# A change to a kernel

A Trainium2 kernel in raw Bass. Each change is traced through the code before it is run; then its result is given, and at the end why.

## The inputs

From the reference program:

~~~python
D_MODEL = 1024
BATCH = 1
SEQ = 512
DEPTH = 1
D_MIX = 2 * D_MODEL
D_ATT = D_MIX // 2
ATT_HEAD_DIM = 64
ATT_HEADS = D_ATT // ATT_HEAD_DIM
ATT_STEPS = 128
DILATIONS = (1, 4, 16)
D_SSM = D_MIX - D_ATT
SSM_HEAD_DIM = 64
SSM_HEADS = D_SSM // SSM_HEAD_DIM
SSM_GROUPS = 2
SSM_STATE = 128
CONV_WIDTH = 4
CHUNK = 128
D_CONV = D_SSM + 2 * SSM_GROUPS * SSM_STATE
D_IN_PROJ = 4 * D_ATT + D_SSM + D_CONV + SSM_HEADS
SPLITS = (D_ATT, 2 * D_ATT, 3 * D_ATT, 4 * D_ATT, 4 * D_ATT + D_SSM, 4 * D_ATT + D_SSM + D_CONV)
NORM_EPS = 1e-5
N_MIXERS = 2
EPS = 1e-6
GDN_QK_HEADS = 8
GDN_V_HEADS = 16
GDN_HEAD_DIM = 128
GDN_CONV = 4
GDN_CHUNK = 64
GDN_QK_W = GDN_QK_HEADS * GDN_HEAD_DIM
GDN_V_W = GDN_V_HEADS * GDN_HEAD_DIM
GDN_CONV_W = 2 * GDN_QK_W + GDN_V_W
GDN_IN = GDN_CONV_W + GDN_V_W + 2 * GDN_V_HEADS
NSA_HEADS = 16
NSA_GROUPS = 4
NSA_HPG = NSA_HEADS // NSA_GROUPS
NSA_HEAD_DIM = 64
NSA_CMP_LEN = 32
NSA_CMP_STRIDE = 16
NSA_SLC_LEN = 64
NSA_TOP_K = 8
def setup_inputs(seed=0):
    out = dict(first_inputs(seed))
    for name, value in second_inputs(seed + 1).items():
        if name != "x":
            out[name + "_2"] = value
    return out
def setup_inputs(seed=0):
    import zlib
    import numpy as np
    out = dict(_drawn_inputs(seed))
    spreads = {}
    factors = {'conv_b': 3.586, 'ada_b_2': 5.19, 'gdn_norm_w_2': 3.151}
    for name, (base, spread) in spreads.items():
        noise = np.random.default_rng([zlib.crc32(name.encode()), seed]).standard_normal(out[name].shape)
        drawn = base * np.exp(spread * noise) if base else spread * noise
        out[name] = jnp.asarray(drawn.astype(out[name].dtype))
    for name, factor in factors.items():
        out[name] = (out[name] * factor).astype(out[name].dtype)
    return out
~~~

## The kernel

This version passes the check below. Parts that the changes do not touch are left out, as marked.

~~~python
from contextlib import ExitStack
import numpy as np
import concourse.bass as bass
from concourse import mybir
F32 = mybir.dt.float32
F32R = mybir.dt.float32r
ALU = mybir.AluOpType
ACT = mybir.ActivationFunctionType
P = 128
SEQ, D_MODEL = 512, 1024
TT = SEQ // P
KT = D_MODEL // P
HALF = KT // 2
COLS = 512
ATT_HEADS, HD = 16, 64
SSM_HEADS, SSM_GROUPS = 16, 2
HPG = SSM_HEADS // SSM_GROUPS
D_CONV1 = 1536
CT1 = D_CONV1 // P
CONV = 4
COL_XBC = 5120
COL_DT = 6656
QK_SCALE = HD ** -0.5
S_OFF = {2: 0, 0: 384, 3: 512, 1: 1024}
S_LEN = 1280
EPS1 = 1e-5
QK_HEADS, V_HEADS = 8, 16
D_CONV2 = 4096
D_Z2 = V_HEADS * P
MOD_COLS = 1536
EPS2 = 1e-6
ALPHA = 2.0 ** 0.25
def attention_bias():
# ... lines 34 to 37 left out
    bias = (-slopes[:, None, None] * dist + log_count) / QK_SCALE
# ... lines 39 to 42 left out
IDENT, UPPER, BELOW, ONES = range(4)
# ... lines 44 to 49 left out
class Phase(ExitStack):
# ... lines 51 to 54 left out
    def sb(self, name, shape, dt=F32):
        return self.enter_context(self.nc.sbuf_tensor(f"{self.name}_{name}", shape, dt))
    def psum(self, name, shape, dt=F32):
        return self.enter_context(self.nc.psum_tensor(f"{self.name}_{name}", shape, dt))
    def sem(self, name):
        s = self.enter_context(self.nc.semaphore(f"{self.name}_{name}"))
        Phase.used.append(s.num)
        return s
# ... lines 63 to 74 left out
    def __init__(self, eng, sem, base=0):
        self.eng, self.sem, self.n, self.base = eng, sem, 0, base
# ... lines 77 to 80 left out
    def wait(self, n=None):
# ... lines 82 to 86 left out
def build(nc, a):
    ctx = ExitStack()
    with ctx:
        def sb(name, shape, dt=F32, c=ctx):
            return c.enter_context(nc.sbuf_tensor(name, shape, dt))
        masks = sb("masks", [P, 4, P])
        small = sb("small", [P, 16 * 5])
        cond = sb("cond", [P, KT])
        resid = sb("resid", [P, TT, D_MODEL])
        modc = sb("modc", [P, 3 * KT])
        row_f = sb("row_f", [P, TT])
        att_f = sb("att_f", [P, TT])
        wba = sb("wba", [P, KT, 2 * V_HEADS])
# ... lines 100 to 118 stand in the diff
def spare_buffers(resid):
    spare = resid[:].rearrange("p t d -> p (t d)")
    pre = spare[:, 0:2 * (CONV - 1 + SEQ)].rearrange("p (j t) -> p j t", j=2)
    acc = spare[:, 2048:2048 + 2 * SEQ].rearrange("p (j t) -> p j t", j=2)
# ... lines 123 to 128 stand in the diff
        self.pre_ready = sem("pre_ready")
        self.taps_done = sem("taps_done")
        self.conv_done = sem("conv_done")
        self.tap_step = sem("tap_step")
    def read_and_silu(self, act, b, par, pair, dst, banks_free):
        nc = self.nc
        tiles = [2 * pair + j for j in range(2)]
        for e in tiles:
# ... lines 137 to 139 left out
        if pair:
            act.wait_ge(self.pre_ready, b * 4 + 4)
            act.sem_inc(banks_free, 1)
        for e in tiles:
            act.wait_ge(self.taps_done, b * 4 + (e + 3))
            if self.bias:
                ins = nc.scalar.activation(dst[:, e, :], self.acc[:, e % 2, :], ACT.Silu,
                                           bias=self.cw[:, 4 * b + e, CONV:CONV + 1])
# ... lines 148 to 150 left out
    def sum_taps(self, dve, b, pair):
        nc = self.nc
        tiles = [2 * pair + j for j in range(2)]
        step, step_of = 6 * pair, {}
        for k in range(CONV):
            for e in tiles:
                tap = self.cw[:, 4 * b + e, k:k + 1]
                src = self.pre[:, e % 2, k:k + SEQ]
                acc = self.acc[:, e % 2, :]
# ... lines 160 to 173 left out
class WeightStream:
    def __init__(self, nc, sem, sb, raw, ahead, projection):
        self.nc, self.raw, self.ahead, self.ahead_count = nc, raw, ahead, 16 * projection
# ... lines 177 to 181 left out
        self.units_used = sem("units_used")
    @staticmethod
    def load_ahead(sp, ahead, to, w, order=(0, 1)):
        for s in order:
            sp.dma_start(to[s], w[:, HALF * s:HALF * (s + 1), 0:COLS]).then_inc(ahead[s], 16)
    def load(self, sp, s, n, src):
        sp.wait_ge(self.lo_ready, n * 2 + (s + 1))
        sp.dma_start(self.raw[s][:], src).then_inc(self.landed[s], 16)
    def round(self, act, s, n):
        if isinstance(n, int) and n == 0:
            act.wait_ge(self.ahead[s], self.ahead_count)
        else:
            act.wait_ge(self.landed[s], n * 16)
        act.wait_ge(self.units_used, n * 2 + (s + 1))
        self.nc.scalar.activation(self.hi[s][:], self.raw[s][:], ACT.Copy).then_inc(self.hi_ready, 1)
# ... lines 197 to 202 left out
    def channels(self, pe, n, par, banks, x_hi, x_lo, banks_free):
        pe.wait_ge(banks_free, n + 1)
        for s in range(2):
# ... lines 206 to 212 left out
            mm.then_inc(self.units_used, 1)
    def tokens(self, pe, n, par, banks, x_hi, x_lo, banks_free):
        pe.wait_ge(banks_free, n + 1)
        for s in range(2):
            self.wait_unit(pe, s, n)
            for t in range(TT):
                for kk in range(HALF):
                    k = HALF * s + kk
                    rows = slice(t * P, (t + 1) * P)
                    mm = three_products(self.nc, banks[:, 4 * par + t, :], x_hi[:, k, rows], x_lo[:, k, rows],
                                        self.hi[s][:, kk, :], self.lo[s][:, kk, :], k == 0, k == KT - 1)
            mm.then_inc(self.units_used, 1)
# ... lines 225 to 230 left out
class StepSizes:
    def __init__(self, nc, sb, sem, soft, raw, bias_row, a_log_row, n_heads, dt, adt):
        self.nc, self.raw, self.bias_row, self.a_log_row, self.dt, self.adt = nc, raw, bias_row, a_log_row, dt, adt
        self.shape = [P, TT, n_heads]
# ... lines 235 to 246 left out
    def exponentials(self, act):
        act.wait_ge(self.abs_ok, 1)
        self.nc.scalar.activation(self.soft[:, 2], self.soft[:, 1], ACT.Exp, scale=-1.0).then_inc(self.exp_ok, 1)
        self.nc.scalar.activation(self.a_exp[:], self.a_log_row, ACT.Exp).then_inc(self.exp_ok, 1)
    def finish(self, dve):
        nc, own = self.nc, self.own
        x, _, u, z, z2, q = (self.soft[:, n] for n in range(6))
# ... lines 254 to 264 left out
        for c in reversed(series[:-1]):
            own.wait()
            own.did(nc.vector.scalar_tensor_tensor(out=q, in0=q, scalar=c, in1=z2, op0=ALU.add, op1=ALU.mult))
        own.wait()
        own.did(nc.vector.scalar_tensor_tensor(out=q, in0=q, scalar=1.0, in1=z, op0=ALU.add, op1=ALU.mult))
        own.wait()
        own.did(nc.vector.tensor_scalar(q, q, 2.0, None, ALU.mult))
        own.wait()
        own.did(nc.vector.scalar_tensor_tensor(out=self.dt, in0=x, scalar=0.0, in1=q, op0=ALU.max, op1=ALU.add))
        own.wait()
# ... lines 275 to 281 stand in the diff
    N_X = B_QK + B_V
    N_Z = N_X + B_X
    ctx = Phase(nc, "projections1")
    with ctx:
        sb, sem = ctx.sb, ctx.sem
        w = WeightStream(nc, sem, sb, raw, ahead, 1)
        x_hi = sb("x_hi", [P, KT, SEQ], F32R)
        x_lo = sb("x_lo", [P, KT, SEQ], F32R)
# ... lines 290 to 297 left out
        pre, acc, soft, rows = spare_buffers(resid)
        ps = ctx.psum("ps1", [P, 8, COLS], F32)
        banks_free = sem("banks_free")
        consts_in = sem("consts_in")
        cond_ok = sem("cond_ok")
        x_in = [sem(f"x_in{i}") for i in range(XP)]
        wdt_in = sem("wdt_in")
        x_hi_ok = sem("x_hi_ok")
        x_lo_ok = sem("x_lo_ok")
        dt_split = sem("dt_split")
# ... lines 308 to 313 stand in the diff
        block = ctx.enter_context(nc.Block())
        @block.sync
        def _(sp):
            for i in range(XP):
                sp.dma_start(x_st[:, KP * i:KP * (i + 1), :], xT[:, KP * i:KP * (i + 1), :]).then_inc(x_in[i], 16)
                if i == 0:
                    with nc.allow_non_contiguous_dma(reason="16 columns of w_in"):
                        sp.dma_start(wdt[:], w_in[:, :, COL_DT:COL_DT + SSM_HEADS]).then_inc(wdt_in, 16)
            def load(n, col):
                for s in range(2):
                    w.load(sp, s, n, w_in[:, HALF * s:HALF * (s + 1), bass.ds(col, COLS)])
            w.load_ahead(sp, ahead, [r[:] for r in raw], w_in)
            sp.dma_start(masks[:], a["masks"]).then_inc(consts_in, 16)
            sp.dma_start(small[:], a["small"].partition_broadcast(P)).then_inc(consts_in, 16)
            sp.dma_start(cw[:], a["conv1"]).then_inc(consts_in, 16)
            sp.dma_start(cond[:], a["c"]).then_inc(consts_in, 16)
            with nc.sync.Fori(1, B_QK + B_V) as n:
                load(n, n * COLS)
            with nc.sync.Fori(0, B_X) as j:
# ... lines 333 to 338 stand in the diff
                ks = slice(KP * i, KP * (i + 1))
                act.wait_ge(x_in[i], 16)
                nc.scalar.activation(x_hi[:, ks, :], x_st[:, ks, :], ACT.Copy).then_inc(x_hi_ok, 1)
                if i == 0:
                    act.wait_ge(wdt_in, 16)
                    nc.scalar.activation(wdt_hi[:], wdt[:], ACT.Copy).then_inc(dt_split, 1)
# ... lines 345 to 347 left out
            def read_out(n, par, dst, func):
                act.wait_ge(w.units_used, n * 2 + 4)
                nc.scalar.activation(dst, ps[:, 4 * par:4 * par + 4, :], func).then_inc(banks_free, 1)
            w.round(act, 0, 0)
            act.wait_ge(dt_made, 1)
            nc.scalar.activation(rows[0:SSM_HEADS, :], ps[0:SSM_HEADS, 7, :], ACT.Copy).then_inc(dt_out, 1)
# ... lines 354 to 358 left out
            act.sem_inc(banks_free, 1)
            act.wait_ge(consts_in, 64)
            nc.scalar.activation(cond[:], cond[:], ACT.Silu).then_inc(cond_ok, 1)
            with nc.scalar.Fori(0, B_QK // 2) as i:
                for par in range(2):
                    round_block(i * 2 + (par + 1))
                    read_out(i * 2 + par, par, qk[:, bass.ds((i * 2 + par) * 4, 4), :], ACT.Copy)
# ... lines 366 to 372 stand in the diff
                n = N_X + b
                round_block(n + 1)
                act.wait_ge(w.units_used, 2 * n + 4)
                for pair in range(2):
                    conv.read_and_silu(act, b, n % 2, pair, xbc[:, 4 * b:4 * b + 4, :], banks_free)
            with nc.scalar.Fori(0, B_Z // 2 - 1) as i:
# ... lines 379 to 388 stand in the diff
            for i in range(XP):
                ks = slice(KP * i, KP * (i + 1))
                dve.wait_ge(x_hi_ok, i + 1)
                nc.vector.tensor_tensor(x_lo[:, ks, :], x_st[:, ks, :], x_hi[:, ks, :], ALU.subtract)\
# ... lines 393 to 399 left out
            nc.vector.memset(pre, 0.0).then_inc(zeroed, 1)
            for s in range(2):
                w.rest(nc.vector, dve, s, 1)
            dve.wait_ge(dt_out, 2)
            dve.wait_ge(consts_in, 64)
            steps.start(dve)
# ... lines 406 to 412 stand in the diff
                    w.rest(nc.vector, dve, s, N_X + 1 + b)
                for pair in range(2):
                    conv.sum_taps(dve, b, pair)
            with nc.vector.Fori(N_Z + 1, N_Z + B_Z) as n:
                for s in range(2):
                    w.rest(nc.vector, dve, s, n)
        @block.tensor
        def _(pe):
            pe.sem_inc(w.units_used, 2)
            pe.sem_inc(banks_free, 1)
# ... lines 423 to 431 left out
            for t in range(TT):
                tr = nc.tensor.transpose(ps[:, 6, t * SSM_HEADS:(t + 1) * SSM_HEADS], rows[0:SSM_HEADS, t * P:(t + 1) * P],
                                         masks[0:SSM_HEADS, IDENT, 0:SSM_HEADS])
            tr.then_inc(dt_made, 1)
            with nc.tensor.Fori(0, B_QK // 2) as i:
                for par in range(2):
                    w.channels(pe, i * 2 + par, par, ps, x_hi, x_lo, banks_free)
            for par in range(2):
                w.tokens(pe, B_QK + par, par, ps, x_hi, x_lo, banks_free)
            for b in range(B_X):
                w.channels(pe, N_X + b, (N_X + b) % 2, ps, x_hi, x_lo, banks_free)
# ... lines 443 to 659 stand in the diff
        sb, sem = ctx.sb, ctx.sem
        G, GW = SSM_GROUPS, HPG * HD
        ident, upper, below, ones = (masks[:, m, :] for m in (IDENT, UPPER, BELOW, ONES))
        decays = sb("decays", [P, 3, TT, SSM_HEADS])
        stage = sb("stage", [P, G, 6, P])
        c_st = sb("c_st", [P, G, P])
        steps_in = sb("steps_in", [P, G, HPG, P])
        E = sb("E", [P, G, HPG, P])
# ... lines 668 to 682 left out
        junk = sb("junk", [P, D_MODEL])
# ... lines 684 to 702 left out
        gate, gate_a = sem("gate"), sem("gate_a")
# ... lines 704 to 708 left out
        block = ctx.enter_context(nc.Block())
# ... lines 710 to 712 left out
        def _(sp):
            def stage_ab(c, g):
                at = bass.ds(c * P, P)
                sp.dma_start(stage[:, g, 0:4, :], xbc[:, 4 * g:4 * g + 4, at]).then_inc(ab_in[g], 16)
                sp.dma_start(stage[:, g, 4:6, :], xbc[:, 8 + g:12:2, at]).then_inc(ab_in[g], 16)
            def stage_c(c, g):
                sp.dma_start(c_st[:, g, :], xbc[:, 10 + g, bass.ds(c * P, P)]).then_inc(c_in[g], 16)
            for g in range(G):
                stage_ab(0, g)
                stage_c(0, g)
            WeightStream.load_ahead(sp, ahead, [r[:] for r in raw], a["w_out"][0].rearrange("(k p) c -> p k c", p=P))
            with nc.sync.Fori(1, TT) as c:
                for g in range(G):
                    sp.wait_ge(cb_made, c * 2 + (g - 1))
                    stage_ab(c, g)
                    sp.wait_ge(yo_made, c * 2 + (g - 1))
                    stage_c(c, g)
        @block.tensor
        def _(pe):
# ... lines 732 to 738 left out
            pe.sem_inc(seg_made, G)
            def ahead(c, g):
                pe.wait_ge(ab_in[g], c * 32 + 32)
                pe.wait_ge(xs_out, c * 2 + (g + 1))
                for t in range(4):
                    tr = nc.tensor.transpose(ps_x[:, 2 * t:2 * t + 2, :].rearrange("p a b -> p (a b)"),
                                             stage[:, g, t, :], ident)
                tr.then_inc(xs_turned, 1)
# ... lines 747 to 787 left out
        def _(act):
            act.wait_ge(sums_ok, 1)
            nc.scalar.activation(decays[:].rearrange("p n c h -> p n (c h)"), ps_c[:, 0:3, 0:TT * SSM_HEADS],
                                 ACT.Exp).then_inc(decays_ok, 1)
            act.wait_ge(decays_ok, 1)
            act.sem_inc(xs_out, 1)
            act.sem_inc(b_out, 1)
            act.sem_inc(e_ok, 1)
            act.sem_inc(att_sq, 1)
            with nc.scalar.Fori(0, TT) as c:
                for g in range(G):
# ... lines 799 to 801 left out
                    nc.scalar.activation(xs_tok[:, g], ps_x[:], ACT.Copy).then_inc(xs_out, 1)
                    act.wait_ge(cb_made, c * 2 + (g + 1))
                    act.wait_ge(st_made, c * 2 + (g + 1))
                    nc.scalar.activation(b_tok[:, g, :], ps_c[:, 0, :], ACT.Copy).then_inc(b_out, 1)
                    act.wait_ge(seg_made, c * 2 + (g + 3))
                    act.wait_ge(m_ok, c * 2 + (g + 1))
# ... lines 808 to 818 stand in the diff
            nc.vector.memset(state[:], 0.0).then_inc(st_step, 1)
            dve.sem_inc(cb_ok, 1)
            dve.sem_inc(m_ok, G)
            dve.sem_inc(xdt_ok, G)
            dve.sem_inc(y_step, 7)
            dve.sem_inc(st_step, 3)
            dve.wait_ge(decays_ok, 1)
            def chunk_heads(values, c, g):
                return values[:, bass.ds(c, 1), g * HPG:(g + 1) * HPG].rearrange("p c h -> p (c h)")
            def ahead(c, g):
# ... lines 829 to 840 left out
            def outputs(c, g, last=False):
# ... lines 842 to 849 left out
                own_half = ps_yd[:].rearrange("p h c -> p (h c)").rearrange("p (q j c) -> p q j c", j=4, c=HD)[:, :, 0:4:3, :]
                nc.vector.tensor_tensor(y[:, g].rearrange("p (q j) c -> p q j c", j=2),
                                        own_half, y[:, g].rearrange("p (q j) c -> p q j c", j=2), ALU.add)\
                    .then_inc(y_step, 1)
                if not last:
                    dve.wait_ge(st_made, c * 2 + (g + 3))
                    dve.wait_ge(st_step, c * 4 + (2 * g + 5))
                    nc.vector.tensor_tensor(state[:, g], ps_st[:], state[:, g], ALU.add).then_inc(st_step, 1)
# ... lines 858 to 864 stand in the diff
            with nc.vector.Fori(0, TT - 1) as c:
                ahead(c, 1)
                outputs(c, 0)
                ahead(c + 1, 0)
                outputs(c, 1)
            ahead(TT - 1, 1)
            outputs(TT - 1, 0, last=True)
            outputs(TT - 1, 1, last=True)
        @block.gpsimd
        def _(pool):
            pool.sem_inc(xskip_ok, G)
            pool.sem_inc(xdte_ok, G)
            pool.wait_ge(decays_ok, 1)
            def step(c, g):
                heads = slice(g * HPG, (g + 1) * HPG)
                pool.wait_ge(seg_made, c * 2 + (g + 1))
                pool.sem_inc(gate, 1)
# ... lines 882 to 887 left out
                pool.sem_inc(gate, 1)
# ... lines 889 to 892 left out
                pool.sem_inc(gate, 1)
# ... lines 894 to 901 left out
            nc.gpsimd.tensor_scalar(att_f[:], att_f[:], 1.0 / D_MODEL, EPS1, ALU.mult, ALU.add).then_inc(att_step, 1)
            pool.wait_ge(att_step, 2)
            nc.gpsimd.tensor_tensor(att_f[:], att_f[:], half_neg[:], ALU.pow).then_inc(att_step, 1)
def output_projection(nc, a, ahead, wba, wba_in, raw, masks, resid, row_f, tokens, w_out, modc):
# ... lines 906 to 911 left out
    ctx = Phase(nc, "output1")
    with ctx:
        sb, sem = ctx.sb, ctx.sem
        ident = masks[:, IDENT, :]
        w = WeightStream(nc, sem, sb, raw, ahead, 2)
# ... lines 917 to 921 left out
        junk = sb("junk", [P, D_MODEL])
# ... lines 923 to 933 left out
        ps_t = ctx.psum("ps_t", [P, 4, COLS], F32)
# ... lines 935 to 941 left out
        turned = sem("turned")
# ... lines 943 to 949 left out
        block = ctx.enter_context(nc.Block())
        @block.sync
        def _(sp):
            def load_unit(u):
                half, j = divmod(u, UNITS)
                src = w_v[:, HALF * j:HALF * (j + 1), half * COLS:(half + 1) * COLS]
                sp.wait_ge(w.lo_ready, u - 1)
                sp.dma_start(raw[u % 2][:], src).then_inc(w.landed[u % 2], 16)
            sp.dma_start(m_g[:], a["mix_g"]).then_inc(m_g_in, 16)
            sp.dma_start(mod_acc[:], resid[:].rearrange("p t d -> p (t d)")[:, 0:3 * D_MODEL]).then_inc(mod_in, 16)
            sp.dma_start(mod_b[:], a["ada_b"]).then_inc(mod_in, 16)
            sp.wait_ge(mod_in, 32)
            sp.dma_start(resid[:], a["x"].rearrange("(t p) d -> p t d", p=P)).then_inc(x_in, 16)
            sp.dma_start(row_g[:], a["ln_g"].partition_broadcast(P)).then_inc(consts_in, 16)
            sp.dma_start(row_b[:], a["ln_b"].partition_broadcast(P)).then_inc(consts_in, 16)
            for u in range(2, NH * UNITS):
                load_unit(u)
            with nc.allow_non_contiguous_dma(reason="32 columns"):
                sp.dma_start(wba[:], w_next[:, :, D_CONV2 + D_Z2:]).then_inc(wba_in, 16)
            for s in range(2):
                sp.wait_ge(w.lo_ready, NH * UNITS - 1 + s)
                w.load_ahead(sp, ahead, [r[:] for r in raw], w_next, (s,))
        TURNS = (8, 4, 4)
        @block.tensor
        def _(pe):
            pe.sem_inc(w.units_used, 2)
            done = 0
            def turn(n):
                nonlocal done
                for e in range(done, done + n):
                    if e >= MT // 2:
                        pe.wait_ge(scaled, TT)
                    if e >= 4:
                        pe.wait_ge(m_lo_ok, e - 3)
                    for t in range(TT):
                        tr = nc.tensor.transpose(ps_t[:, e % 4, t * P:(t + 1) * P], tokens[:, t, e * P:(e + 1) * P], ident)
                    tr.then_inc(turned, 1)
                done += n
            turn(TURNS[0])
            for half in range(NH):
                for j in range(UNITS):
# ... lines 991 to 995 left out
                    for t in range(TT):
                        if half and j == 0:
                            pe.wait_ge(added, (half - 1) * TT + t + 1)
                        for kk in range(HALF):
                            k = HALF * j + kk
                            rows = slice(t * P, (t + 1) * P)
# ... lines 1002 to 1014 left out
        def _(act):
# ... lines 1016 to 1024 left out
            for t in range(TT):
                if t:
                    act.wait_ge(sum_ok, t)
                nc.scalar.activation(junk[:], tokens[:, t, D_MODEL:], ACT.Square,
                                     accum_out=sumsq[:, t:t + 1]).then_inc(sum_ok, 1)
# ... lines 1030 to 1043 left out
        def _(pool):
# ... lines 1045 to 1135 left out
def second_mixer(nc, a, ahead, wba, wba_in, raw, masks, resid, row_f, modc, small, z):
    w_in = a["gdn_w_in"][0].rearrange("(k p) c -> p k c", p=P)
    w_out = a["gdn_w_out"][0].rearrange("(k p) c -> p k c", p=P)
    kept = a["qkv"]
    B_CONV, B_Z, N_BA = D_CONV2 // COLS, D_Z2 // COLS, 2 * V_HEADS
    NB, HB = 2, 4
    ctx = Phase(nc, "mixer2")
    with ctx:
        sb, sem = ctx.sb, ctx.sem
        ident, upper, below, ones = (masks[:, m, :] for m in (IDENT, UPPER, BELOW, ONES))
# ... lines 1146 to 1179 left out
        half = sb("half", [P, 2, HB * TT])
        sums = sb("sums", [P, 2, 2, TT])
        ms = sb("ms", [P, 2, TT])
        rs = sb("rs", [P, 2, 2, TT])
        pre, acc, soft, rows = spare_buffers(resid)
# ... lines 1185 to 1198 left out
        qt = sb("qt", [P, 2, P])
        S = sb("S", [P, 2, P])
        junk = sb("junk", [P, 2, P])
# ... lines 1202 to 1215 left out
        steps, E = es[:, 0], es[:, 1]
# ... lines 1217 to 1227 left out
        ps = ctx.psum("ps", [P, 8, COLS])
# ... lines 1229 to 1239 left out
        banks_free = sem("banks_free")
# ... lines 1241 to 1244 left out
        zeroed = sem("zeroed")
# ... lines 1246 to 1256 left out
        turned = sem("turned")
# ... lines 1258 to 1301 left out
        OUT_UNITS = ((0, 0, 0, 0), (1, 0, 4, 0), (0, 0, 0, 1), (1, 1, 4, 1),
# ... lines 1303 to 1305 left out
        block = ctx.enter_context(nc.Block())
        def out_count(v, place):
            return sum(OUT_UNITS[n][place] == OUT_UNITS[v][place] for n in range(v + 1))
# ... lines 1309 to 1332 left out
            def load(n):
                for s in range(2):
                    w.load(sp, s, n, w_in[:, HALF * s:HALF * (s + 1), n * COLS:(n + 1) * COLS])
# ... lines 1336 to 1342 left out
            def stage_v(i, j):
                tile = 2 * QK_HEADS + i * (2 * HB) + 2 * j
                sp.dma_start(vst, kept[tile:tile + 2].rearrange("e p t -> p e t")).then_inc(vst_in, 16)
# ... lines 1346 to 2239 left out
            def finish(i, j):
                dve.wait_ge(rs_ok, at(i, 1, j, 1))
                if i == 0 and j == 0:
                    dve.wait_ge(zp_out, TT * B_Z)
                for h in range(2):
                    for c in range(TT):
                        at_z = i * (2 * HB * P) + (2 * j + h) * P
                        zz = z[:, c, at_z:at_z + P]
                        nc.vector.scalar_tensor_tensor(out=zz, in0=O[j % 2][:, h, c, :], scalar=rs[:, j % 2, h, c:c + 1],
                                                       in1=zz, op0=ALU.mult, op1=ALU.mult).then_inc(z_ok, 1)
# ... lines 2250 to 2378 left out
~~~

## The check

Each version is built for the chip and then run in the instruction-level simulator with its race detector on. The run must end, and the outputs must be finite and agree with the reference within bounds. A version can fail by a data race, a semaphore race, a deadlock, NaN or inf, wrong values, a read of memory that it has not written, or a refusal by the build. The simulator fills memory that was never written with NaN and refuses most reads of bytes that still belong to an earlier tile.

## Change 1, to the kernel above

~~~diff
--- before.py
+++ after.py
@@ -100,19 +100,21 @@
         wba_in = ctx.enter_context(nc.semaphore("wba_in"))
         raw = [sb(f"raw{i}", [P, HALF, COLS]) for i in range(2)]
         ahead = [ctx.enter_context(nc.semaphore(f"ahead{i}")) for i in range(2)]
+        bias_in = [ctx.enter_context(nc.semaphore(f"bias_in{i}")) for i in range(4)]
         pool_dmas = [ctx.enter_context(nc.semaphore(f"pool_dma{i}")) for i in range(2)]
         with ExitStack() as first:
-            tok = sb("tok", [P, TT, 3 * 1024], c=first)
+            tok = sb("tok", [P, TT, 2 * D_MODEL], c=first)
             with ExitStack() as scans:
                 xbc = sb("xbc", [P, CT1, SEQ], c=scans)
                 dt = sb("dt", [P, TT, SSM_HEADS], c=scans)
                 adt = sb("adt", [P, TT, SSM_HEADS], c=scans)
                 with ExitStack() as heads:
                     qk = sb("qk", [P, 16, SEQ], c=heads)
-                    projections1(nc, a, ahead, raw, masks, small, cond, resid, qk, tok, xbc, dt, adt)
-                    attention(nc, a, resid, raw, masks, cond, qk, tok, pool_dmas)
+                    vals = sb("vals", [P, TT, ATT_HEADS, HD + 1], c=heads)
+                    projections1(nc, a, ahead, raw, masks, small, cond, resid, qk, vals, tok, xbc, dt, adt, bias_in)
+                    attention(nc, a, resid, raw, masks, cond, qk, vals, tok, bias_in, pool_dmas)
                 ssd(nc, a, ahead, raw, att_f, masks, small, tok, xbc, dt, adt)
-            output_projection(nc, a, ahead, wba, wba_in, raw, masks, resid, row_f, tok[:, :, 1024:], a["w_out"], modc)
+            output_projection(nc, a, ahead, wba, wba_in, raw, masks, resid, row_f, tok, a["w_out"], modc)
         with ExitStack() as second:
             z = sb("z", [P, TT, D_Z2], c=second)
             second_mixer(nc, a, ahead, wba, wba_in, raw, masks, resid, row_f, modc, small, z)
@@ -123,6 +125,9 @@
     soft = spare[:, 3072:3072 + 6 * TT * SSM_HEADS].rearrange("p (n t h) -> p n t h", n=6, t=TT)
     rows = spare[:, 3456:3456 + SEQ]
     return pre, acc, soft, rows
+def early_bias(resid):
+    spare = resid[:].rearrange("p t d -> p (t d)")
+    return [spare[:, 3 * D_MODEL + SEQ * i:3 * D_MODEL + SEQ * (i + 1)] for i in range(2)]
 class ConvStream:
     def __init__(self, nc, sem, pre, acc, cw, banks, bias):
         self.nc, self.pre, self.acc, self.cw, self.banks, self.bias = nc, pre, acc, cw, banks, bias
@@ -275,7 +280,7 @@
         return nc.vector.scalar_tensor_tensor(out=self.adt, in0=self.dt, scalar=-1.0,
                                               in1=self.a_exp[:].unsqueeze(1).broadcast_to(self.shape),
                                               op0=ALU.mult, op1=ALU.mult)
-def projections1(nc, a, ahead, raw, masks, small, cond, resid, qk, tok, xbc, dt, adt):
+def projections1(nc, a, ahead, raw, masks, small, cond, resid, qk, vals, tok, xbc, dt, adt, bias_in):
     w_in = a["w_in"][0].rearrange("(k p) c -> p k c", p=P)
     xT = a["xT"].rearrange("(k p) t -> p k t", p=P)
     B_QK, B_V, B_X, B_Z = 4, 2, D_CONV1 // COLS, 4
@@ -308,6 +313,8 @@
         dt_made = sem("dt_made")
         dt_out = sem("dt_out")
         zeroed = sem("zeroed")
+        ones_ok = sem("ones_ok")
+        sizes_ok = sem("sizes_ok")
         conv = ConvStream(nc, sem, pre, acc, cw, ps, True)
         steps = StepSizes(nc, sb, sem, soft, dt_raw[:], small[:, 0:SSM_HEADS], small[:, SSM_HEADS:2 * SSM_HEADS], SSM_HEADS,
                           dt[:], adt[:])
@@ -333,6 +340,9 @@
                 load(j + N_X, j * COLS + COL_XBC)
             with nc.sync.Fori(0, B_Z) as j:
                 load(j + N_Z, j * COLS + (B_QK + B_V) * COLS)
+            sp.wait_ge(sizes_ok, 1)
+            for h, to in enumerate(early_bias(resid)):
+                sp.dma_start(to, a["att_bias"][h]).then_inc(bias_in[h], 16)
         @block.scalar
         def _(act):
             for i in range(XP):
@@ -366,7 +376,12 @@
             steps.exponentials(act)
             for par in range(2):
                 round_block(B_QK + par + 1)
-                read_out(B_QK + par, par, tok[:, :, par * COLS:(par + 1) * COLS], ACT.Copy)
+                n = B_QK + par
+                act.wait_ge(w.units_used, n * 2 + 4)
+                act.wait_ge(ones_ok, 1)
+                nc.scalar.activation(vals[:, :, 8 * par:8 * par + 8, 0:HD],
+                                     ps[:, 4 * par:4 * par + 4, :].rearrange("p t (h c) -> p t h c", c=HD), ACT.Copy)\
+                    .then_inc(banks_free, 1)
             act.wait_ge(zeroed, 1)
             act.sem_inc(conv.conv_done, 2)
             for b in range(B_X):
@@ -379,10 +394,13 @@
                 for j in range(2):
                     round_block(i * 2 + (N_Z + j + 1))
                     read_out(i * 2 + (N_Z + j), (N_Z + j) % 2,
-                             tok[:, :, bass.ds(i * (2 * COLS) + (B_V + j) * COLS, COLS)], ACT.Silu)
+                             tok[:, :, bass.ds(i * (2 * COLS) + j * COLS, COLS)], ACT.Silu)
             round_block(N_Z + B_Z - 1)
-            read_out(N_Z + B_Z - 2, (N_Z + B_Z) % 2, tok[:, :, 4 * COLS:5 * COLS], ACT.Silu)
-            read_out(N_Z + B_Z - 1, (N_Z + B_Z - 1) % 2, tok[:, :, 5 * COLS:6 * COLS], ACT.Silu)
+            read_out(N_Z + B_Z - 2, (N_Z + B_Z) % 2, tok[:, :, 2 * COLS:3 * COLS], ACT.Silu)
+            read_out(N_Z + B_Z - 1, (N_Z + B_Z - 1) % 2, tok[:, :, 3 * COLS:4 * COLS], ACT.Silu)
+        @block.gpsimd
+        def _(pool):
+            nc.gpsimd.memset(vals[:, :, :, HD:], 1.0).then_inc(ones_ok, 1)
         @block.vector
         def _(dve):
             dve.sem_inc(w.lo_ready, 2)
@@ -406,7 +424,7 @@
             with nc.vector.Fori(2, N_X + 1) as n:
                 for s in range(2):
                     w.rest(nc.vector, dve, s, n)
-            steps.finish(dve)
+            steps.finish(dve).then_inc(sizes_ok, 1)
             dve.sem_inc(conv.taps_done, 2)
             for b in range(B_X):
                 for s in range(2):
@@ -443,217 +461,202 @@
             with nc.tensor.Fori(0, B_Z // 2) as i:
                 for j in range(2):
                     w.tokens(pe, i * 2 + (N_Z + j), (N_Z + j) % 2, ps, x_hi, x_lo, banks_free)
-def attention(nc, a, resid, raw, masks, cond, qk, tok, pool_dmas):
+def attention(nc, a, resid, raw, masks, cond, qk, vals, tok, bias_in, pool_dmas):
     ctx = Phase(nc, "attention")
     with ctx:
         sb, sem = ctx.sb, ctx.sem
         ident = masks[:, IDENT, :]
-        q_pad = sb("q_pad", [P, 2, 2, SEQ])
-        k_st = sb("k_st", [P, 2, SEQ])
-        v_st = sb("v_st", [P, 2, TT, P])
-        bias = sb("bias", [P, 4, SEQ])
+        bias = early_bias(resid) + [sb(f"bias{i}", [P, SEQ])[:] for i in range(2)]
         probs = sb("probs", [P, 4, S_LEN])
         probsT = sb("probsT", [P, 2, S_LEN])
         negmax = sb("negmax", [P, 4, TT])
-        sums = sb("sums", [P, 4, TT])
         recip = sb("recip", [P, 2, TT])
-        y_raw = sb("y_raw", [P, 2, TT, HD])
-        ps_s = ctx.psum("ps_s", [P, 3 * 512], F32)
-        ps_t = ctx.psum("ps_t", [P, 3 * 512], F32)
-        ps_o = ctx.psum("ps_o", [P, 2, TT, P], F32)
-        zeroed = sem("zeroed")
-        qk_in = [sem(f"qk_in{i}") for i in range(2)]
-        v_in = [sem(f"v_in{i}") for i in range(2)]
-        bias_in = [sem(f"bias_in{i}") for i in range(4)]
+        ps_s = ctx.psum("ps_s", [P, 5, 512], F32)
+        ps_t = ctx.psum("ps_t", [P, 512], F32)
+        ps_o = ctx.psum("ps_o", [P, 2, 512], F32)
         scored = sem("scored")
         biased = sem("biased")
         exped = sem("exped")
         turned = sem("turned")
-        turned_out = sem("turned_out")
+        out_a, out_v = sem("out_a"), sem("out_v")
         valued = sem("valued")
         recip_ok = sem("recip_ok")
-        y_norm = sem("y_norm")
         y_done = sem("y_done")
-        gate = sem("gate")
         mod_acc = resid[:].rearrange("p t d -> p (t d)")[:, 0:3 * D_MODEL]
-        ada = [raw[i][:].rearrange("p k c -> p (k c)")[:, 0:MOD_COLS] for i in range(2)]
-        ada_in = pool_dmas
+        ada = [raw[i][:].rearrange("p k c -> p (k c)")[:, 0:MOD_COLS] for i in range(2)]\
+            + [sb(f"ada{i}", [P, MOD_COLS])[:] for i in range(2)]
+        ada_in = list(pool_dmas) + [sem(f"ada_in{i}") for i in range(2)]
         mod_step = sem("mod_step")
         mod_scaled = sem("mod_scaled")
-        mod_gate = sem("mod_gate")
-        ITER = ATT_HEADS // 4
+        PAIRS = ATT_HEADS // 2
+        ORDER = ((0, 3), (1, 3), (0, 1), (1, 2), (0, 2), (1, 0), (0, 0), (1, 1))
+        TILES = ((3, 1, 2, 0), (3, 2, 0, 1))
+        PARTS = ((3,), (2, 0), (1,))
+        PART_AT, PART_LEN = (512, 0, 1024), (512, 512, 256)
+        def score_bank(x, qt):
+            keys = (qt + 1) * P
+            if qt == 3:
+                return ps_s[:, x, 0:keys]
+            if qt == 1:
+                return ps_s[:, 4, 256 * x:256 * x + keys]
+            return ps_s[:, 2 + x, 0:keys] if qt == 2 else ps_s[:, 2 + x, 384:384 + keys]
+        def biased_count(h, qt):
+            return 4 * h + 1 + TILES[h % 2].index(qt)
+        def out_count(h, n):
+            return (h + 1, 2 * h) if n == 0 else (h + 1, 2 * h + n)
         block = ctx.enter_context(nc.Block())
         @block.sync
         def _(sp):
-            def stage_qk(j, slot):
-                sp.dma_start(q_pad[0:64, slot, 0, :], qk[0:64, bass.ds(j, 1), :]).then_inc(qk_in[slot], 16)
-                sp.dma_start(q_pad[64:128, slot, 1, :], qk[64:128, bass.ds(j, 1), :]).then_inc(qk_in[slot], 16)
-                sp.dma_start(k_st[:, slot, :], qk[:, bass.ds(j + 8, 1), :]).then_inc(qk_in[slot], 16)
-            def stage_v(j, slot):
-                sp.dma_start(v_st[:, slot, :, :], tok[:, :, bass.ds(j * P, P)]).then_inc(v_in[slot], 16)
-            def stage_bias(h, slot):
-                sp.dma_start(bias[:, slot, :], a["att_bias"][bass.ds(h, 1)].rearrange("o p c -> p (o c)"))\
-                  .then_inc(bias_in[slot], 16)
-            stage_qk(0, 0)
-            for h in range(2):
-                stage_bias(h, h)
-            stage_qk(1, 1)
-            for h in range(2, 4):
-                stage_bias(h, h)
-            for j in range(2):
-                stage_v(j, j)
-            with nc.sync.Fori(1, ITER) as i:
-                for pp in range(2):
-                    sp.wait_ge(scored, i * 16 + (8 * pp - 8))
-                    stage_qk(i * 2 + pp, pp)
-                    sp.wait_ge(biased, i * 16 + (8 * pp - 8))
-                    for hh in (2 * pp, 2 * pp + 1):
-                        stage_bias(i * 4 + hh, hh)
-                    sp.wait_ge(valued, i * 4 + 2 * pp)
-                    stage_v(i * 2 + pp, pp)
-        def query_tiles():
-            return (3, 2, 0, 1)
+            def load_bias(h):
+                sp.dma_start(bias[h % 4], a["att_bias"][h]).then_inc(bias_in[h % 4], 16)
+            load_bias(2)
+            load_bias(3)
+            for h in range(4, ATT_HEADS):
+                sp.wait_ge(biased, 4 * (h - 4) + 4)
+                load_bias(h)
         @block.tensor
         def _(pe):
-            def scores(i, hh, first=False):
-                slot = hh // 2
-                pe.wait_ge(qk_in[slot], i * 48 + 48)
-                if not first:
-                    pe.wait_ge(biased, i * 16 + 4 * hh)
-                for qt in query_tiles():
-                    keys = (qt + 1) * P
-                    nc.tensor.matmul(ps_s[:, S_OFF[qt]:S_OFF[qt] + keys],
-                                     q_pad[:, slot, hh % 2, qt * P:(qt + 1) * P], k_st[:, slot, 0:keys],
+            def scores(p):
+                for n, (x, qt) in enumerate(ORDER):
+                    if p:
+                        pe.wait_ge(biased, biased_count(2 * p - 2 + x, qt))
+                    if (x, qt) == (1, 1):
+                        pe.wait_ge(scored, 8 * p + 1 + ORDER.index((0, 1)))
+                    rows = slice(64 * x, 64 * x + 64)
+                    nc.tensor.matmul(score_bank(x, qt), qk[rows, p, qt * P:(qt + 1) * P], qk[rows, 8 + p, 0:(qt + 1) * P],
                                      start=True, stop=True).then_inc(scored, 1)
-            def turn(i, hh):
-                for n, tiles in enumerate(((3,), (2, 0), (1,))):
-                    pe.wait_ge(turned_out, i * 12 + (3 * hh + n + 1))
-                    for qt in tiles:
-                        pe.wait_ge(exped, i * 16 + (4 * hh + 1 + query_tiles().index(qt)))
-                        for kt in range(qt + 1):
-                            at = S_OFF[qt] + kt * P
-                            tr = nc.tensor.transpose(ps_t[:, at:at + P], probs[:, hh, at:at + P], ident)
-                    tr.then_inc(turned, 1)
-            def values(i, hh):
-                pe.wait_ge(v_in[hh // 2], i * 16 + 16)
-                pe.wait_ge(y_norm, i * 4 + (hh + 1))
-                for n, tiles in enumerate(((3,), (2, 0), (1,))):
-                    pe.wait_ge(turned_out, i * 12 + (3 * hh + n + 4))
-                    for qt in tiles:
-                        for kt in range(qt + 1):
-                            at = S_OFF[qt] + kt * P
-                            mm = nc.tensor.matmul(ps_o[:, hh % 2, qt, :], probsT[:, hh % 2, at:at + P],
-                                                  v_st[:, hh // 2, kt, :], start=(kt == 0), stop=(kt == qt))
-                mm.then_inc(valued, 1)
-            pe.wait_ge(zeroed, 4)
-            scores(0, 0, first=True)
-            scores(0, 1)
-            def heads(i, last):
-                for hh in range(4):
-                    turn(i, hh)
-                    if hh < 2:
-                        scores(i, hh + 2)
-                    elif not last:
-                        scores(i + 1, hh - 2)
-                    values(i, hh)
-            with nc.tensor.Fori(0, ITER - 1) as i:
-                heads(i, False)
-            heads(ITER - 1, True)
+            def turn(h, n):
+                if n == 0:
+                    if h:
+                        pe.wait_ge(out_v, out_count(h - 1, 2)[1])
+                else:
+                    by_a, by_v = out_count(h, n - 1)
+                    pe.wait_ge(out_a, by_a)
+                    if n == 2:
+                        pe.wait_ge(out_v, by_v)
+                for qt in PARTS[n]:
+                    pe.wait_ge(exped, biased_count(h, qt))
+                    for kt in range(qt + 1):
+                        at = S_OFF[qt] + kt * P
+                        tr = nc.tensor.transpose(ps_t[:, at - PART_AT[n]:at - PART_AT[n] + P], probs[:, h % 4, at:at + P], ident)
+                tr.then_inc(turned, 1)
+            def values(h, n):
+                by_a, by_v = out_count(h, n)
+                if n:
+                    pe.wait_ge(out_v, by_v)
+                else:
+                    pe.wait_ge(out_a, by_a)
+                    if h >= 2:
+                        pe.wait_ge(y_done, 4 * (h - 1))
+                for qt in PARTS[n]:
+                    for kt in range(qt + 1):
+                        at = S_OFF[qt] + kt * P
+                        mm = nc.tensor.matmul(ps_o[:, h % 2, 65 * qt:65 * qt + 65], probsT[:, h % 2, at:at + P],
+                                              vals[:, kt, h, 0:65], start=(kt == 0), stop=(kt == qt), skip_group_check=True)
+                if n == 2:
+                    mm.then_inc(valued, 1)
+            scores(0)
+            for h in range(ATT_HEADS):
+                for n in range(3):
+                    turn(h, n)
+                    if h:
+                        values(h - 1, n)
+                if h % 2 == 0 and h + 2 < ATT_HEADS:
+                    scores(h // 2 + 1)
+            for n in range(3):
+                values(ATT_HEADS - 1, n)
         @block.gpsimd
         def _(pool):
             for part in range(2):
                 nc.gpsimd.memset(mod_acc[:, part * MOD_COLS:(part + 1) * MOD_COLS], 0.0).then_inc(mod_step, 1)
             rows = a["ada_w"][0].rearrange("(k p) c -> p k c", p=P)
-            def load(k, part):
-                pool.dma_start(ada[part], rows[:, bass.ds(k, 1), part * MOD_COLS:(part + 1) * MOD_COLS]
-                               .rearrange("p k c -> p (k c)")).then_inc(ada_in[part], 16)
-            def add(k, part):
-                pool.wait_ge(mod_scaled, k * 2 + (part + 1))
-                pool.wait_ge(mod_step, k * 2 + (part + 1))
+            def load(m):
+                k, part = divmod(m, 2)
+                pool.dma_start(ada[m % 4], rows[:, k, part * MOD_COLS:(part + 1) * MOD_COLS]).then_inc(ada_in[m % 4], 16)
+            for m in range(4):
+                load(m)
+            for m in range(2 * KT):
+                part = m % 2
                 acc = mod_acc[:, part * MOD_COLS:(part + 1) * MOD_COLS]
-                nc.gpsimd.tensor_tensor(acc, acc, ada[part], ALU.add).then_inc(mod_step, 1)
-            for part in range(2):
-                load(0, part)
-            with nc.gpsimd.Fori(0, KT - 1) as k:
-                for part in range(2):
-                    add(k, part)
-                    pool.wait_ge(mod_step, k * 2 + (part + 3))
-                    load(k + 1, part)
-            for part in range(2):
-                add(KT - 1, part)
+                pool.wait_ge(mod_scaled, m + 1)
+                pool.wait_ge(mod_step, m + 1)
+                nc.gpsimd.tensor_tensor(acc, acc, ada[m % 4], ALU.add).then_inc(mod_step, 1)
+                if m + 4 < 2 * KT:
+                    pool.wait_ge(mod_step, m + 3)
+                    load(m + 4)
         @block.vector
         def _(dve):
-            for slot in range(2):
-                nc.vector.memset(q_pad[64:128, slot, 0, :], 0.0).then_inc(zeroed, 1)
-                nc.vector.memset(q_pad[0:64, slot, 1, :], 0.0).then_inc(zeroed, 1)
-            dve.sem_inc(turned_out, 3)
-            dve.sem_inc(y_norm, 2)
-            def add_bias(i, hh):
-                dve.wait_ge(bias_in[hh], i * 16 + 16)
-                dve.wait_ge(turned, i * 12 + (3 * hh + 3))
-                for n, qt in enumerate(query_tiles()):
-                    dve.wait_ge(scored, i * 16 + (4 * hh + (3 if n == 1 else n + 1)))
-                    dve.sem_inc(gate, 1)
+            def add_bias(h):
+                x = h % 2
+                dve.wait_ge(bias_in[h % 4], 16 * (h // 4 + 1))
+                if h >= 4:
+                    dve.wait_ge(turned, 3 * (h - 4) + 3)
+                for qt in TILES[x]:
+                    dve.wait_ge(scored, 8 * (h // 2) + 1 + ORDER.index((x, qt)))
                     keys = (qt + 1) * P
                     at = S_OFF[qt]
                     nc.vector.tensor_tensor_reduce(
-                        probs[:, hh, at:at + keys], ps_s[:, at:at + keys], bias[:, hh, SEQ - keys:SEQ],
-                        -QK_SCALE, 3e38, ALU.add, ALU.min, negmax[:, hh, qt:qt + 1]).then_inc(biased, 1)
-            def turned_to_sbuf(i, hh):
-                for n, (at, size) in enumerate(((512, 512), (0, 512), (1024, 256))):
-                    dve.wait_ge(turned, i * 12 + (3 * hh + n + 13))
-                    if n == 0:
-                        dve.wait_ge(valued, i * 4 + (hh + 1))
-                    nc.vector.tensor_copy(probsT[:, hh % 2, at:at + size], ps_t[:, at:at + size])\
-                        .then_inc(turned_out, 1)
-            def finish(i, hh):
-                col = (i * 4 + hh) * HD + 1024
-                dve.wait_ge(valued, i * 4 + (hh + 3))
-                nc.vector.reciprocal(recip[:, hh % 2, :], sums[:, hh, :]).then_inc(recip_ok, 1)
-                dve.wait_ge(recip_ok, i * 4 + (hh + 5))
-                half = (hh % 2) * HD
-                nc.vector.tensor_tensor(y_raw[:, hh % 2, :, :], ps_o[:, hh % 2, :, half:half + HD],
-                                        recip[:, hh % 2, :].unsqueeze(2).broadcast_to([P, TT, HD]),
-                                        ALU.mult).then_inc(y_norm, 1)
-                dve.wait_ge(y_norm, i * 4 + (hh + 3))
-                y = tok[:, :, bass.ds(col, HD)]
-                nc.vector.tensor_tensor(y, y_raw[:, hh % 2, :, :], y, ALU.mult).then_inc(y_done, 1)
-            add_bias(0, 0)
-            add_bias(0, 1)
-            def heads(i, last, start=0):
-                for hh in range(4):
-                    turned_to_sbuf(i, hh)
-                    if hh < 2:
-                        add_bias(i, hh + 2)
-                    elif not last:
-                        add_bias(i + 1, hh - 2)
-                    finish(i, hh)
-            with nc.vector.Fori(0, ITER - 1) as i:
-                heads(i, False)
-            heads(ITER - 1, True)
+                        probs[:, h % 4, at:at + keys], score_bank(x, qt), bias[h % 4][:, SEQ - keys:SEQ],
+                        -QK_SCALE, 3e38, ALU.add, ALU.min, negmax[:, h % 4, qt:qt + 1]).then_inc(biased, 1)
+            def copy_out(h):
+                for n in (1, 2):
+                    dve.wait_ge(turned, 3 * h + n + 1)
+                    if h >= 2 and n == 1:
+                        dve.wait_ge(valued, h - 1)
+                    nc.vector.tensor_copy(probsT[:, h % 2, PART_AT[n]:PART_AT[n] + PART_LEN[n]], ps_t[:, 0:PART_LEN[n]])\
+                        .then_inc(out_v, 1)
+            def finish(h):
+                x = h % 2
+                dve.wait_ge(valued, h + 1)
+                sums = ps_o[:, x, 0:65 * TT].rearrange("p (t c) -> p t c", c=65)
+                nc.vector.reciprocal(recip[:, x, :], sums[:, :, HD]).then_inc(recip_ok, 1)
+                dve.wait_ge(recip_ok, h + 1)
+                for qt in range(TT):
+                    y = tok[:, qt, h * HD:(h + 1) * HD]
+                    nc.vector.scalar_tensor_tensor(out=y, in0=sums[:, qt, 0:HD], scalar=recip[:, x, qt:qt + 1], in1=y,
+                                                   op0=ALU.mult, op1=ALU.mult).then_inc(y_done, 1)
+            add_bias(0)
+            add_bias(1)
+            for p in range(PAIRS):
+                copy_out(2 * p)
+                if p:
+                    finish(2 * p - 1)
+                if p + 1 < PAIRS:
+                    add_bias(2 * p + 2)
+                copy_out(2 * p + 1)
+                if p + 1 < PAIRS:
+                    add_bias(2 * p + 3)
+                finish(2 * p)
+            finish(ATT_HEADS - 1)
         @block.scalar
         def _(act):
-            act.sem_inc(turned, 12)
-            act.sem_inc(valued, 2)
-            act.sem_inc(recip_ok, 4)
-            def exponentials(i, hh):
-                for n, qt in enumerate(query_tiles()):
+            def exponentials(h):
+                for qt in TILES[h % 2]:
                     keys = (qt + 1) * P
                     at = S_OFF[qt]
-                    act.wait_ge(biased, i * 16 + (4 * hh + n + 1))
-                    if n == 0:
-                        act.wait_ge(recip_ok, i * 4 + (hh + 1))
-                    nc.scalar.activation(probs[:, hh, at:at + keys], probs[:, hh, at:at + keys], ACT.Exp,
-                                         scale=-1.0, bias=negmax[:, hh, qt:qt + 1],
-                                         accum_out=sums[:, hh, qt:qt + 1]).then_inc(exped, 1)
-            with nc.scalar.Fori(0, ITER) as i:
-                for hh in range(4):
-                    exponentials(i, hh)
-                    part, k = hh % 2, i * 2 + hh // 2
-                    act.wait_ge(ada_in[part], k * 16 + 16)
-                    act.sem_inc(mod_gate, 1)
-                    nc.scalar.activation(ada[part], ada[part], ACT.Copy,
-                                         scale=cond[:, bass.ds(k, 1)]).then_inc(mod_scaled, 1)
+                    act.wait_ge(biased, biased_count(h, qt))
+                    nc.scalar.activation(probs[:, h % 4, at:at + keys], probs[:, h % 4, at:at + keys], ACT.Exp,
+                                         scale=-1.0, bias=negmax[:, h % 4, qt:qt + 1]).then_inc(exped, 1)
+            def copy_out(h):
+                act.wait_ge(turned, 3 * h + 1)
+                if h >= 2:
+                    act.wait_ge(valued, h - 1)
+                nc.scalar.activation(probsT[:, h % 2, PART_AT[0]:PART_AT[0] + PART_LEN[0]], ps_t[:, 0:PART_LEN[0]],
+                                     ACT.Copy).then_inc(out_a, 1)
+            def scale(m):
+                act.wait_ge(ada_in[m % 4], 16 * (m // 4 + 1))
+                nc.scalar.activation(ada[m % 4], ada[m % 4], ACT.Copy, scale=cond[:, m // 2:m // 2 + 1]).then_inc(mod_scaled, 1)
+            exponentials(0)
+            exponentials(1)
+            for p in range(PAIRS):
+                copy_out(2 * p)
+                scale(2 * p)
+                copy_out(2 * p + 1)
+                if p + 1 < PAIRS:
+                    exponentials(2 * p + 2)
+                scale(2 * p + 1)
+                if p + 1 < PAIRS:
+                    exponentials(2 * p + 3)
 def ssd(nc, a, ahead, raw, att_f, masks, small, tok, xbc, dt, adt):
     ctx = Phase(nc, "ssd")
     with ctx:
@@ -808,11 +811,11 @@
                     nc.scalar.activation(E[:, g], ps_seg[:], ACT.Exp).then_inc(e_ok, 1)
                 act.wait_ge(att_sq, c + 1)
                 act.sem_inc(gate_a, 1)
-                nc.scalar.activation(junk[:], tok[:, bass.ds(c, 1), D_MODEL:2 * D_MODEL].rearrange("p c d -> p (c d)"),
+                nc.scalar.activation(junk[:], tok[:, bass.ds(c, 1), 0:D_MODEL].rearrange("p c d -> p (c d)"),
                                      ACT.Square, accum_out=att_f[:, bass.ds(c, 1)]).then_inc(att_sq, 1)
             act.wait_ge(att_step, 3)
             for t in range(TT):
-                rows = tok[:, t, D_MODEL:2 * D_MODEL]
+                rows = tok[:, t, 0:D_MODEL]
                 nc.scalar.activation(rows, rows, ACT.Copy, scale=att_f[:, t:t + 1])
         @block.vector
         def _(dve):
@@ -858,7 +861,7 @@
                 dve.wait_ge(xskip_ok, c * 2 + (g + 3))
                 dve.wait_ge(y_step, c * 8 + (4 * g + 9))
                 nc.vector.tensor_tensor(y[:, g], y[:, g], xskip[:, g], ALU.add).then_inc(y_step, 1)
-                z = tok[:, bass.ds(c, 1), 2048 + g * GW:2048 + (g + 1) * GW].rearrange("p c (h e) -> p (c h) e", h=HPG)
+                z = tok[:, bass.ds(c, 1), 1024 + g * GW:1024 + (g + 1) * GW].rearrange("p c (h e) -> p (c h) e", h=HPG)
                 dve.wait_ge(y_step, c * 8 + (4 * g + 10))
                 nc.vector.tensor_tensor(z, y[:, g], z, ALU.mult).then_inc(y_step, 1)
             ahead(0, 0)
~~~

### Trace

1. The diff, in order.
   - build: four `bias_in` semaphores, `tok` narrows to 2048 columns, new `vals` [P,4,16,65].
   - `early_bias`: views of `resid` at 3072:3584 and 3584:4096.
   - projections1: `ones_ok`, `sizes_ok`, two bias DMAs; V goes to `vals`, z to `tok` 0:2048; a GpSimd memset of column 64.
   - attention: Q and K are read in place from `qk` by partition halves. PSUM becomes `ps_s` (5 banks), `ps_t` (1), `ps_o` (2). New counters are `out_a` and `out_v`, there are four `ada` slots, and the sums come from the 65th column.
   - ssd: `tok` offsets move down by 1024. output_projection receives `tok` whole.

2. Do the early bias DMAs overwrite live scratch? `soft` is 3072:3456, `rows` 3456:3968, `acc` 2048:3072. SP waits for `sizes_ok` 1, attached to the last instruction of `steps.finish`. That instruction follows an `own.wait()`, and the `dt` operation before it is the last printed reader of `soft`. `rows` was read by the transposes before `dt_made`, and DVE passed `dt_out` 2 before `steps.start`. `acc` ends where bias 0 begins. `mod_acc` is 0:3072, also disjoint. Closed.

3. Space. `tok` loses 16384 bytes and `vals` adds 16640, so projections1 grows by 256. Formed sum: persistent small tensors and `resid` 19936, `raw` 16384, `tok` 32768, `xbc` 24576, `dt`/`adt` 512, `qk` 32768, `vals` 16640, together 143584. With `x_hi`/`x_lo` 32768 and hi/lo weights (taken as 32768), 209120; small step-size and `cw` tensors bring about 211200 against about 212800. The declaration of `x_st` is left out, so the exact total cannot be formed. Attention removes 22592 bytes of staging (counting half of `bias`) and adds 12288. PSUM is 5+1+2 = 8 banks.

4. Who writes `vals`? The ones column comes from the GpSimd memset. Block par=0 writes heads 0..7 and par=1 heads 8..15, columns 0:64, after `units_used` and `ones_ok`. Both precede the end of the projections block. z: i=0 writes 0:512 and 512:1024, the tail writes 1024:1536 and 1536:2048. The attention gate reads `h * HD`, ssd reads from 1024, and the squares read 0:1024. The offsets agree.

5. Bias counts. Head 0 waits `bias_in[0]` 16, sent in projections1; head 4 waits 32, sent after `biased` 4; head 12 waits 64. Heads 2 and 3 are loaded in attention. `probs` slot reuse for h=4 waits `turned` 3, which implies the exponentials of head 0 finished. These close.

6. `ps_t` has one bank. turn(0,1) waits `out_a` 1, turn(0,2) waits `out_v` 1, turn(1,0) waits `out_v` 2. For h=15, turn(15,0) waits 30, and turn(15,2) waits `out_a` 16 and `out_v` 31. Each reuse follows its copy. `ps_o`: values(2,0) waits `y_done` 4, after head 0's four multiplications read that bank; values(15,0) waits 56, heads 0..13. Closed.

7. Could the queues lock? PE reaches scores(1) after turn(0,2), which needs ACT's copy of part 0 and DVE's copy of part 1. DVE issues add_bias(0), add_bias(1), copy_out(0), all fed by scores(0). turn(1,2) needs `out_v` 3; DVE first does add_bias(2), fed by scores(1) already issued. finish(1) waits `valued` 2 after copy_out(2), while PE does values(1,2) after turn(2,2), which needs only `out_v` 5. The last trip has no further scores. No cycle appears.

8. The ada ring: m=0 adds after `mod_scaled` 1 and `mod_step` 1. load(4) waits `mod_step` 3, so add 0 is complete. m=15 waits 16 on each. Each slot receives four DMAs and the last wait is 64. Whether a phase semaphore suits a Pool DMA depends on left-out lines and is not judged.

9. Row tiles. x=0 contracts partitions 0..63 and x=1 partitions 64..127, so two row tiles may run together. The Trainium skill's PSUM page says that different row tiles must not write one bank together. Banks: (0,3) bank 0, (1,3) bank 1, (0,2) and (0,0) bank 2, (1,2) and (1,0) bank 3, (0,1) and (1,1) bank 4. Only bank 4 mixes x, and (1,1) waits `scored` 8p+3, the completion of (0,1). PE against PE closes.

10. Does the same hold between PE and DVE? The order gives `scored` values for p=0: (0,3)=1, (1,3)=2, (0,1)=3, (1,2)=4, (0,2)=5, (1,0)=6, (0,0)=7, (1,1)=8. DVE for head 0 takes tiles 3, 1, 2, 0 and waits 1, 3, 5, 7.
   - Tile 2: after `scored` 5, DVE reads bank 2 columns 0:384. PE still has (0,0) to issue, writing bank 2 columns 384:512. At p=0 PE has no `biased` wait at all.
   - Tile 1: after 3, DVE reads bank 4 columns 0:256, and (1,1) writes bank 4 columns 256:512 with only the PE-side wait of step 9.
   The columns are disjoint, but the PSUM page ("PSUM bank collisions raise a hardware error") requires guarding by bank and quadrant, and both accesses span all partitions.

11. Does a later wait order them for p>0? (0,0) of p=1 waits `biased_count(0,0)` = 4, the previous pair's read. Nothing names the current pair's tile 2, whose count is 4*2+3 = 11. For p=7, (0,0) waits 4*12+4 = 52, while the current read ends at 4*14+3 = 59. The gap repeats in every pair. The removed `add_bias` had `3 if n == 1 else n + 1`: tile 2, sharing a bank with tile 0, waited until tile 0 was scored too. That wait went with the old block.

12. Does head 1 suffer likewise? Its tile 2 waits 4 and bank 3 is written again by (1,0)=6, but DVE already waited 7 for head 0's tile 0. That one closes. Across pairs, scores(p+1) follow turn(2p,2), which waits on a DVE copy after add_bias(2p+1), so the old pair's reads are finished.

13. Timing of the open one: after (0,2), only the short (1,0) of 128 columns precedes (0,0), while DVE reads 384 columns. If DVE begins promptly, the read spans the write. Bank 4 has more matmuls between and is less likely to meet, but is equally unordered.

14. Weighing: data paths, counters and slots close. The unordered DVE read of bank 2 beside the PE write of (0,0), first possible in pair 0, and bank 4's read beside (1,1), stand open. The forecast is a PSUM bank conflict reported as a data race, before any output is compared.

Verdict before the run: it fails with a data race (chance of passing: 22 in 100).

### Result

The version failed with a data race.

~~~text
PsumBankConflict: PSUM bank conflict (core 0): PE WRITE(attention_ps_s) and the earlier DVE READ(attention_ps_s) both use PSUM bank 4, partitions 0-31, and nothing orders them: the earlier instruction is DVE instruction #101 and engine PE is only synchronized with DVE instructions through #98.
Prior Instruction I-2343 : DVE TENSOR_TENSOR_REDUCE_ADD_MIN wait:S[attention_scored]>=3 out=[dt.float32@attention_probs_set+1024:[[5120, 128], [1, 256]], dt.float32@attention_negmax_set+1:[[16, 128], [1, 1]]] in=[dt.float32@attention_ps_s_set+2048:[[2560, 128], [1, 256]], dt.float32@resid_set+3328:[[4096, 128], [1, 256]], 300000000000000000000000000000000000000, -0.125] isa_opcode=174 verify=True op_name=TENSOR_TENSOR_REDUCE_ADD_MIN rd1_en=True subdim=0 shape=CustomDveShape.TTSS imm2=0.0 row=1 perf_max=0 stateful=False 
Current Instruction I-1628 :  PE Matmult wait:S[attention_scored]>=3 out=[dt.float32@attention_ps_s_set+2304:[[2560, 128], [1, 256]]] in=[dt.float32@qk_set+528384:[[8192, 64], [1, 256]], dt.float32@qk_set+524416:[[8192, 64], [1, 128]]] start_tensor_calc=True stop_tensor_calc=True tile_size=(64, 128) tile_position=(64, 0)  update:S[attention_scored]++1
~~~

## Trying a fix

Step 10 found this: DVE #101, waiting `scored` 3, reads (0,1) at bank 4 +2048 while PE I-1628 writes (1,1) at +2304; PE knows DVE only through #98. The repair must also cover bank 2, where tile 2 waits 5 although (0,0) is count 7.

~~~diff
--- before.py
+++ after.py
@@ -501,4 +501,13 @@
                 return ps_s[:, 4, 256 * x:256 * x + keys]
             return ps_s[:, 2 + x, 0:keys] if qt == 2 else ps_s[:, 2 + x, 384:384 + keys]
+        def scored_count(h, qt):
+            x = h % 2
+            if qt == 3:
+                sharing = ((x, 3),)
+            elif qt == 1:
+                sharing = ((0, 1), (1, 1))
+            else:
+                sharing = ((x, 2), (x, 0))
+            return 8 * (h // 2) + 1 + max(ORDER.index(tile) for tile in sharing)
         def biased_count(h, qt):
             return 4 * h + 1 + TILES[h % 2].index(qt)
@@ -593,5 +602,5 @@
                     dve.wait_ge(turned, 3 * (h - 4) + 3)
                 for qt in TILES[x]:
-                    dve.wait_ge(scored, 8 * (h // 2) + 1 + ORDER.index((x, qt)))
+                    dve.wait_ge(scored, scored_count(h, qt))
                     keys = (qt + 1) * P
                     at = S_OFF[qt]
~~~

Each DVE score read now follows the pair's last PE write to its bank: 7 for bank 2, 6 for bank 3, 8 for bank 4. PE's `biased` waits name only the previous pair, so all eight scores can finish without those reads and no cycle forms. Pair to pair, `turn(2p,2)` already waits for a later DVE copy. No space is added. Phase semaphores on Pool DMAs and later values remain unproven, but passing is favoured. Chance of passing: 77 in 100.

The patched version stopped with an error in the simulator.

~~~text
RuntimeError: Attempt to update semaphore #146 mixer2_m_turned but it's being used by a software dma
~~~

### A second try, on top of the first

The run shows that the first fault is gone and that it hid another: the bank conflict in `attention` no longer appears, and the simulator stops in the later phase `mixer2`. The message says that semaphore #146, named `mixer2_m_turned`, still belongs to a software DMA. The change made `ada_in = list(pool_dmas) + [sem(f"ada_in{i}") for i in range(2)]`. `load(m)` starts Pool DMAs on `ada_in[m % 4]`, so slots 2 and 3 put `attention`'s phase semaphores on software DMAs. Leaving the phase frees their numbers, and `mixer2` likely drew one of them, where a non-DMA update is refused. The two `pool_dmas`, held by `build`'s `ctx`, are never handed on. The repair must hold all four semaphores there; sharing two between four slots would mix DMAs in flight.

~~~diff
--- before.py
+++ after.py
@@ -102,5 +102,5 @@
         ahead = [ctx.enter_context(nc.semaphore(f"ahead{i}")) for i in range(2)]
         bias_in = [ctx.enter_context(nc.semaphore(f"bias_in{i}")) for i in range(4)]
-        pool_dmas = [ctx.enter_context(nc.semaphore(f"pool_dma{i}")) for i in range(2)]
+        pool_dmas = [ctx.enter_context(nc.semaphore(f"pool_dma{i}")) for i in range(4)]
         with ExitStack() as first:
             tok = sb("tok", [P, TT, 2 * D_MODEL], c=first)
@@ -486,5 +486,5 @@
         ada = [raw[i][:].rearrange("p k c -> p (k c)")[:, 0:MOD_COLS] for i in range(2)]\
             + [sb(f"ada{i}", [P, MOD_COLS])[:] for i in range(2)]
-        ada_in = list(pool_dmas) + [sem(f"ada_in{i}") for i in range(2)]
+        ada_in = pool_dmas
         mod_step = sem("mod_step")
         mod_scaled = sem("mod_scaled")
~~~

Four semaphores now live for the whole kernel, so no later phase can draw one that a Pool DMA used. The waits of 16 to 64 per slot are unchanged, since each starts at zero. Every other phase has two fewer free numbers. The simulator had already run to `mixer2`, so `attention` and its races are behind; only the second half and the values remain open. Chance of passing: 90 in 100.

The patched version passed the check.

The run confirms that neither message returns; the patched version was not run on a chip. The patch cures both faults. That `mixer2` drew an `ada_in` number was a guess at left-out lines, which the run bears out. Head 0 reads tile 1 second, so tiles 2 and 0 also sit behind `scored` 8: overlap is given up, and their waits of 7 never bind. `TILES` could place tile 1 last.

## Why change 1 failed

The deciding rule is in the Trainium skill's PSUM page: engines are kept apart by bank and quadrant, not by column. Before the change, tile 1's scores had a bank to themselves, columns 1024:1280 of `ps_s`, and `scores` for a head waited until the previous head's reads were done. The change put both heads' tile 1 in one bank.

A chip could be harmed: the PSUM page measured a TensorE write beside a VectorE read in one bank and quadrant, at disjoint columns too, as an error with mostly wrong reads. Whether the two overlap here depends on timing, since four matmuls stand between (0,1) and (1,1).

The second fault has another rule: a semaphore that still belongs to a software DMA must not pass to a later phase for ordinary updates. The simulator's refusal shows this, and the skill's DMA page asks for a dedicated semaphore. The runs do not show whether a chip would be harmed by it. Before the change, `ada_in = pool_dmas` kept to two semaphores held by `build`.

The trace in hindsight. Step 10 decided the first fault, naming both unordered pairs, bank 4's among them. Step 11 rightly showed that the gap repeats and which old wait was lost.

Step 7 is false in "which needs only `out_v` 5": `turn(2,2)` also waits `out_a` 3 and `exped` 10. No cycle follows from that.

Step 13's guess that bank 4 "is less likely to meet" did not foretell the report, which names bank 4 in pair 0.

The other open pair, bank 2's tile 2 read beside (0,0), is closed in the patched version too: that read comes after the wait for `scored` 8.

Step 8 asked the right question about a phase semaphore on a Pool DMA and left it unjudged; it was the second fault, hidden until the first was mended. Step 3's 211200 rested on left-out lines; the runs show only that the build went through.

To carry over. When a change packs several matmul outputs into one PSUM bank and splits the consumer's wait per tile, check for each read that every matmul of the same round writing that bank and quadrant is ordered before the read or waits for it, whatever columns it writes. A wait on the previous round's reads does not cover this. When a change adds Pool DMAs, check also that no later phase can draw their semaphores for ordinary updates while they still belong to a software DMA.
